# A change to a kernel

A Trainium2 kernel in raw Bass. Each change is traced through the code before it is run; then its result is given, and at the end why.

## The inputs

From the reference program:

~~~python
D_MODEL = 1024
BATCH = 1
SEQ = 512
DEPTH = 1
DEC_BATCH = 8
DEC_SEQ = 8
PAST_LEN = 2048
PAGE_SIZE = 128
SSM_EXPAND = 2
D_INNER = SSM_EXPAND * D_MODEL
SSM_HEAD_DIM = 64
SSM_HEADS = D_INNER // SSM_HEAD_DIM
SSM_GROUPS = 4
SSM_HPG = SSM_HEADS // SSM_GROUPS
SSM_STATE = 128
CONV_WIDTH = 4
CONV_DIM = D_INNER + 2 * SSM_GROUPS * SSM_STATE
SSD_CHUNK = 128
ATTN_HEADS = 16
ATTN_HEAD_DIM = 64
ATTN_WIDTH = ATTN_HEADS * ATTN_HEAD_DIM
KV_HEADS = 2
HEADS_PER_KV = ATTN_HEADS // KV_HEADS
KV_WIDTH = 2 * KV_HEADS * ATTN_HEAD_DIM
CMP_BLOCK = 64
SEL_BLOCK = CMP_BLOCK
SEL_TOPK = 16
SEL_BONUS = 1000.0
WINDOW = 512
WIN_QBLOCK = 128
SEL_QBLOCK = 32
ATTN_SCALE = ATTN_HEAD_DIM ** -0.5
PEER_HEADS = 8
PEER_KEYS = 128
N_EXPERTS = PEER_KEYS * PEER_KEYS
PEER_QDIM = 256
PEER_HALF = PEER_QDIM // 2
PEER_TOPK = 16
PEER_TOKEN_CHUNK = 128
EPS = 1e-6
PROJ_SIZES = (D_INNER, CONV_DIM, SSM_HEADS, ATTN_WIDTH, KV_WIDTH, KV_WIDTH, KV_WIDTH, 3 * ATTN_HEADS, 2 * D_MODEL)
~~~

The reference program's inputs, by name, type and shape:

~~~text
x_prompt: float32 [1, 512, 1024]
x_sample: float32 [8, 8, 1024]
cache_cmp_kv: float32 [1, 160, 128, 2, 2, 64]
cache_sel_kv: float32 [1, 160, 128, 2, 2, 64]
cache_win_kv: float32 [1, 8, 512, 2, 2, 64]
state_ssm: float32 [1, 8, 32, 64, 128]
state_conv: float32 [1, 8, 3, 3072]
page_table: int32 [8, 16]
norm_mix_w: float32 [1, 1024]
w_in: float32 [1, 1024, 9040]
conv_w: float32 [1, 4, 3072]
conv_b: float32 [1, 3072]
dt_bias: float32 [1, 32]
a_log: float32 [1, 32]
d_skip: float32 [1, 32]
ssm_norm_w: float32 [1, 2048]
w_ssm_branch: float32 [1, 2048, 1024]
w_attn_branch: float32 [1, 1024, 1024]
w_out: float32 [1, 1024, 1024]
norm_ffn_w: float32 [1, 1024]
peer_wq: float32 [1, 1024, 2048]
peer_sub_keys: float32 [1, 8, 2, 128, 128]
peer_u: float32 [1, 16384, 1024]
peer_v: float32 [1, 16384, 1024]
final_norm_w: float32 [1024]
~~~

## The kernel

This version passes the check below. Parts that the changes do not touch are left out, as marked.

~~~python
from contextlib import ExitStack
import concourse.bass as bass
from concourse import mybir
F32 = mybir.dt.float32
BF16 = mybir.dt.bfloat16
U32 = mybir.dt.uint32
I32 = mybir.dt.int32
ALU = mybir.AluOpType
ACT = mybir.ActivationFunctionType
AX = mybir.AxisListType
P = 128
D = 1024
SEQ = 512
NB = 8
DS = 8
NS = NB * DS
T = SEQ + NS
# ... lines 18 to 20 left out
HEADS = 32
HP = 64
GROUPS = 4
# ... lines 24 to 27 left out
AH = 16
HD = 64
KVH = 2
HPK = AH // KVH
PAST = 2048
PAGE = 128
NPAGES = PAST // PAGE
WINDOW = 512
CMP = 64
# ... lines 37 to 50 left out
KVW = 2 * KVH * HD
# ... lines 52 to 62 left out
class Link:
    def __init__(self, eng, sem):
        self.eng, self.sem, self.n = eng, sem, 0
    def __call__(self, ins):
        self.n += 1
        ins.then_inc(self.sem, 1)
        self.eng.wait_ge(self.sem, self.n)
def stage_norm(nc, k):
    with ExitStack() as ctx:
        sb = lambda n, s, d=F32: ctx.enter_context(nc.sbuf_tensor(n, s, d))
        sem = lambda n: ctx.enter_context(nc.semaphore(n))
# ... lines 74 to 78 left out
        mean = sb("n_mean", [P, TILES])
# ... lines 80 to 84 left out
        scaled, turned, vec_turned, evacuated, dve_own = (
            sem("n_scaled"), sem("n_turned"), sem("n_vec_turned"), sem("n_evacuated"), sem("n_dve_own"))
        block = ctx.enter_context(nc.Block())
# ... lines 88 to 186 left out
def stage_conv(nc, k):
    with ExitStack() as ctx:
        sb = lambda n, s, d=F32: ctx.enter_context(nc.sbuf_tensor(n, s, d))
        sem = lambda n: ctx.enter_context(nc.semaphore(n))
# ... lines 191 to 201 left out
        state_in, projected, filled, convolved, activated = (
            sem("c_state_in"), sem("c_projected"), sem("c_filled"), sem("c_convolved"), sem("c_activated"))
        turned, dve_own, tailed, tail_turned, padded, written = (
            sem("c_turned"), sem("c_dve_own"), sem("c_tailed"), sem("c_tail_turned"), sem("c_padded"),
            sem("c_written"))
        block = ctx.enter_context(nc.Block())
        per = WB // P
        N = CT_TILES
# ... lines 210 to 214 left out
        def _(sp):
            sp.dma_start(state[:], k.state_conv[0].rearrange("b w c -> (b w) c")).then_inc(state_in, 16)
            for i in range(N // per):
                if i >= NW:
                    sp.wait_ge(projected, per * (i - NW + 1))
                sp.dma_start(wbuf[:, i % NW], w_view(k.w_in, COL_XBC + WB * i, WB)).then_inc(w_in[i % NW], 16)
            sp.wait_ge(tail_turned, N)
            sp.dma_start(k.new_conv_prompt[0, 0], tails[0:3, :]).then_inc(written, 16)
            sp.dma_start(k.new_conv_sample[0].rearrange("b w c -> (b w) c"), tails[3:27, :]).then_inc(written, 16)
            sp.wait_ge(written, 32)
        @block.gpsimd
        def _(pool):
            nc.gpsimd.memset(k.dt[:], 0.0)
            nc.gpsimd.memset(cin_p[:, :, 0:3], 0.0).then_inc(padded, 1)
# ... lines 229 to 331 left out
        sem = lambda n: ctx.enter_context(nc.semaphore(f"{name}_{n}"))
# ... lines 333 to 336 left out
        block = ctx.enter_context(nc.Block())
        @block.sync
        def _(sp):
            for i, (col, width, _, _) in enumerate(blocks):
                if i >= NW:
                    sp.wait_ge(projected, TILES * (i - NW + 1))
                sp.dma_start(wbuf[:, i % NW, :, 0:width], w_view(k.w_in, col, width)).then_inc(w_in[i % NW], 16)
        @block.tensor
        def _(pe):
            for i, (_, width, _, _) in enumerate(blocks):
                pe.wait_ge(w_in[i % NW], 16 * (i // NW + 1))
                for t in range(TILES):
                    n = TILES * i + t
                    if n >= NBANK:
                        pe.wait_ge(stored, n - NBANK + 1)
                    r = rows(t)
                    for kk in range(KD):
                        last = nc.tensor.matmul(k.ps[0:r, n % NBANK, 0:width], k.hT[:, kk, P * t:P * t + r],
                                                wbuf[:, i % NW, kk, 0:width], start=(kk == 0), stop=(kk == KD - 1))
                    last.then_inc(projected, 1)
        @block.scalar
        def _(act):
            for i, (_, width, dst, func) in enumerate(blocks):
                for t in range(TILES):
                    n = TILES * i + t
                    act.wait_ge(projected, n + 1)
                    nc.scalar.activation(dst(t), k.ps[0:rows(t), n % NBANK, 0:width], func).then_inc(stored, 1)
def stage_decays(nc, k):
    with ExitStack() as ctx:
        sb = lambda n, s, d=F32: ctx.enter_context(nc.sbuf_tensor(n, s, d))
        sem = lambda n: ctx.enter_context(nc.semaphore(n))
        shape = [P, TILES, HEADS]
        absx, u, lnw, zero, den = (sb(f"d_{n}", shape) for n in ("absx", "u", "lnw", "zero", "den"))
        abs_done, exp_done, plus_one, ln_done, step_done, summed, negated, exps, own_s = (
            sem(f"d_{n}") for n in ("abs", "exp", "plus_one", "ln", "step", "summed", "negated", "exps", "own"))
        block = ctx.enter_context(nc.Block())
# ... lines 373 to 433 left out
        sb = lambda n, s, d=F32: ctx.enter_context(nc.sbuf_tensor(n, s, d))
        sem = lambda n: ctx.enter_context(nc.semaphore("ss_" + n))
# ... lines 436 to 442 left out
        xdt_done, xde_done, selected, turned, copied, read_out, contributed, updated = (
            sem(n) for n in ("xdt_done", "xde_done", "selected", "turned", "copied", "read_out", "contributed",
                             "updated"))
        block = ctx.enter_context(nc.Block())
# ... lines 447 to 450 left out
        def _(sp):
            for b in range(NB):
                if b >= NH0:
                    sp.wait_ge(h0_out[b % NH0], 16 * (b // NH0))
                sp.dma_start(h0[:, b % NH0], view(k.state_ssm, b)).then_inc(h0_in[b % NH0], 16)
                if b >= 1:
                    sp.wait_ge(updated, 4 * b)
                    sp.dma_start(view(k.new_ssm_sample, b - 1), h0[:, (b - 1) % NH0]).then_inc(h0_out[(b - 1) % NH0], 16)
            sp.wait_ge(updated, 4 * NB)
            sp.dma_start(view(k.new_ssm_sample, NB - 1), h0[:, (NB - 1) % NH0]).then_inc(h0_out[(NB - 1) % NH0], 16)
            for i in range(NH0):
                sp.wait_ge(h0_out[i], 16 * len(range(i, NB, NH0)))
        @block.gpsimd
        def _(pool):
            g = nc.gpsimd
            x3 = k.xnat[0:NS, 4, :].rearrange("p (h q) -> p h q", q=HP)
            o3 = xde[:].rearrange("p (h q) -> p h q", q=HP)
            g.tensor_tensor(o3, x3, by_head(k.dt[0:NS, 4, :], NS, HEADS), ALU.mult).then_inc(xdt_done, 1)
            pool.wait_ge(xdt_done, 1)
            g.tensor_tensor(o3, o3, by_head(k.to_end[0:NS, 4, :], NS, HEADS), ALU.mult).then_inc(xde_done, 1)
            for b in range(NB):
                if b >= 2:
                    pool.wait_ge(contributed, 4 * (b - 1))
                g.tensor_scalar(bsel[:, b % 2, :], k.Bnat[0:NS, 4, :], k.same[:, DS * b:DS * b + 1], 1.0,
                                ALU.mult, ALU.mult).then_inc(selected, 1)
# ... lines 476 to 513 left out
        def _(act):
            for q in range(QUADS):
                act.wait_ge(turned, q + 1)
                if q >= 2:
                    act.wait_ge(read_out, q - 1)
                nc.scalar.copy(h0t[:, q % 2], k.ps[:, q % 2, :].rearrange("p (i n) -> p i n", i=4)).then_inc(copied, 1)
            act.wait_ge(read_out, QUADS)
            for i in range(2):
                last = nc.scalar.copy(k.yt[:, 8 * i:8 * i + 8, :], k.ps[:, 4 + i, :].rearrange("p (f n) -> p f n", f=8))
            last.then_inc(copied, 1)
# ... lines 524 to 538 left out
        sb = lambda n, s, d=F32: ctx.enter_context(nc.sbuf_tensor(n, s, d))
        sem = lambda n: ctx.enter_context(nc.semaphore("s_" + n))
# ... lines 541 to 547 left out
            sem(n) for n in ("scored", "decayed", "exped", "weighted", "diag", "offs", "states", "xdt_done",
                             "xde_done", "dx_done", "y_done", "updated", "own", "h_turned", "h_copied", "h_stored",
                             "squared"))
        block = ctx.enter_context(nc.Block())
        U = TILES * GROUPS
# ... lines 553 to 712 left out
        def _(sp):
            sp.wait_ge(h_copied, 4)
            sp.dma_start(k.new_ssm_prompt[0, 0].rearrange("h p n -> (h p) n").rearrange("(f q) n -> q f n", q=P),
                         hout[:]).then_inc(h_stored, 16)
            sp.wait_ge(h_stored, 16)
def stage_gate(nc, k):
    with ExitStack() as ctx:
        sb = lambda n, s, d=F32: ctx.enter_context(nc.sbuf_tensor(n, s, d))
        sem = lambda n: ctx.enter_context(nc.semaphore("g_" + n))
        ms = sb("g_ms", [P, TILES])
        rstd = sb("g_rstd", [P, TILES])
        mean_done, rooted, scaled, turned, stored, own_s = (
            sem(n) for n in ("mean", "rooted", "scaled", "turned", "stored", "own"))
        block = ctx.enter_context(nc.Block())
# ... lines 727 to 759 left out
        def _(act):
            act.wait_ge(mean_done, 2)
            nc.scalar.activation(rstd[:, 0:4], ms[:, 0:4], ACT.Sqrt).then_inc(rooted, 1)
            nc.scalar.activation(rstd[0:NS, 4:5], ms[0:NS, 4:5], ACT.Sqrt).then_inc(rooted, 1)
            for n in range(1, 4 * TILES, 2):
                act.wait_ge(turned, n + 1)
                store(nc.scalar, n, stored_act)
# ... lines 767 to 781 left out
        sb = lambda n, s, d=F32: ctx.enter_context(nc.sbuf_tensor(f"{name}_{n}", s, d))
        sem = lambda n: ctx.enter_context(nc.semaphore(f"{name}_{n}"))
# ... lines 784 to 789 left out
        gated, projected, sigmoids, merged, own_s = (
            sem(n) for n in ("gated", "projected", "sigmoids", "merged", "own"))
        block = ctx.enter_context(nc.Block())
# ... lines 793 to 795 left out
        def _(sp):
            for i in range(KD // per):
                if i >= NW:
                    sp.wait_ge(projected, per * (i - NW + 1))
                s = i % NW
                sp.dma_start(wg[:, s], w_view(k.w_in, gate_col + WB * i, WB)).then_inc(w_in[s], 16)
                for dst, src in load_w(wp[:, s], w, WB * i, WB):
                    sp.dma_start(dst, src).then_inc(w_in[s], 16)
# ... lines 804 to 823 left out
        def _(act):
            for m in range(KD):
                b = 3 * (m % 2)
                act.wait_ge(projected, m + 1)
                if m >= 2:
                    act.wait_ge(merged, m - 1)
                nc.scalar.activation(sig[:, m % 2, 0:SEQ], k.ps[:, b, :], ACT.Sigmoid)
                nc.scalar.activation(sig[:, m % 2, SEQ:T], k.ps[:, b + 2, 0:NS], ACT.Sigmoid).then_inc(sigmoids, 1)
# ... lines 832 to 852 left out
        sem = lambda n: ctx.enter_context(nc.semaphore("q_" + n))
# ... lines 854 to 857 left out
        block = ctx.enter_context(nc.Block())
# ... lines 859 to 865 left out
        def _(sp):
            for i, (cols, _, _) in enumerate(jobs):
                if i >= NW:
                    sp.wait_ge(projected, i - NW + 1)
                for g in range(KVH):
                    sp.dma_start(wbuf[:, i % NW, :, g, :], w_view(k.w_in, cols(g), HD)).then_inc(w_in[i % NW], 16)
        @block.tensor
        def _(pe):
            for i in range(len(jobs)):
                s, b = i % NW, 2 * (i % 4)
                pe.wait_ge(w_in[s], 32 * (i // NW + 1))
                if i >= 4:
                    pe.wait_ge(stored, i - 3)
                for bank, cols in ((k.ps[:, b, :], slice(0, SEQ)), (k.ps[:, b + 1, 0:NS], slice(SEQ, T))):
                    for f in range(KD):
                        last = nc.tensor.matmul(bank, wbuf[:, s, f].rearrange("p g d -> p (g d)"), k.hT[:, f, cols],
                                                start=(f == 0), stop=(f == KD - 1))
                last.then_inc(projected, 1)
        @block.scalar
        def _(act):
            for i, (_, dst, scale) in enumerate(jobs):
                b = 2 * (i % 4)
                act.wait_ge(projected, i + 1)
                nc.scalar.activation(dst[:, 0:SEQ], k.ps[:, b, :], ACT.Copy, scale=scale)
                nc.scalar.activation(dst[:, SEQ:T], k.ps[:, b + 1, 0:NS], ACT.Copy, scale=scale).then_inc(stored, 1)
# ... lines 891 to 893 left out
def stage_cmp_prompt(nc, k):
    with ExitStack() as ctx:
        sb = lambda n, s, d=F32: ctx.enter_context(nc.sbuf_tensor("cp_" + n, s, d))
        sem = lambda n: ctx.enter_context(nc.semaphore("cp_" + n))
        N = NCMP_P
        ind = sb("ind", [P, 4, AH, N])
# ... lines 900 to 902 left out
        kcT = sb("kcT", [P, N])
# ... lines 904 to 908 left out
        pT = sb("pT", [P, 4, P])
        consts, means, mean_copied, scored, weighed, turned, turned_copied, out_done, stored, own_s, pool_s, exped, shifted = (
            sem(n) for n in ("consts", "means", "mean_copied", "scored", "weighed", "turned", "turned_copied",
                             "out_done", "stored", "own", "pool", "exped", "shifted"))
        written = sem("written")
        block = ctx.enter_context(nc.Block())
        @block.sync
        def _(sp):
# ... lines 917 to 924 left out
            old = k.cache_win_kv[0].rearrange("b t g c d -> b t (g c d)")
# ... lines 926 to 931 left out
        def _(pool):
# ... lines 933 to 936 left out
            own(g.affine_select(out=ind[:], in_=ind[:], compare_op=ALU.is_ge, fill=0.0, base=0, pattern=pat,
                                channel_multiplier=1))
            own(g.affine_select(out=ind[:], in_=ind[:], compare_op=ALU.is_ge, fill=0.0, base=CMP - 1,
                                pattern=[[-P, 4], [0, AH], [CMP, N]], channel_multiplier=-1))
            own(g.memset(seen[:], 1.0))
            own(g.affine_select(out=seen[:], in_=seen[:], compare_op=ALU.is_ge, fill=0.0, base=-(CMP - 1),
                                pattern=[[P, 4], [-CMP, N]], channel_multiplier=1))
            own(g.tensor_scalar(unseen[:], seen[:], -NEG, NEG, ALU.mult, ALU.add))
            own(g.memset(own_head[:], 1.0))
            own(g.affine_select(out=own_head[:], in_=own_head[:], compare_op=ALU.is_ge, fill=0.0, base=0,
                                pattern=[[-N, HPK], [-N * HPK, KVH]], channel_multiplier=1))
            g.affine_select(out=own_head[:], in_=own_head[:], compare_op=ALU.is_ge, fill=0.0, base=N - 1,
                            pattern=[[N, HPK], [N * HPK, KVH]], channel_multiplier=-1).then_inc(consts, 1)
# ... lines 950 to 985 left out
        def _(act):
            for t in range(4):
                act.wait_ge(shifted, t + 1)
                nc.scalar.activation(s[:, t], s[:, t], ACT.Exp).then_inc(exped, 1)
        @block.vector
        def _(dve):
# ... lines 992 to 1001 left out
            last.then_inc(mean_copied, 1)
            three = [P, AH, N]
            wide = lambda a: a.rearrange("p (h a) -> p h a", a=1).broadcast_to(three)
            over = lambda a: a.rearrange("p (a n) -> p a n", a=1).broadcast_to([P, HPK, N])
            for t in range(4):
                dve.wait_ge(scored, t + 1)
# ... lines 1008 to 1012 left out
                v.tensor_tensor(s[:, t], s[:, t], wide(m[:, t, :]), ALU.subtract).then_inc(shifted, 1)
            for t in range(4):
                dve.wait_ge(exped, t + 1)
                for g in range(KVH):
                    half = s[:, t, HPK * g:HPK * g + HPK, :]
# ... lines 1018 to 1022 left out
                v.tensor_tensor(s[:, t], s[:, t], wide(den[:, t, :]), ALU.mult).then_inc(weighed, 1)
            for t in range(4):
                dve.wait_ge(turned, t + 1)
                v.tensor_copy(pT[:, t, :], k.ps[:, 0, 0:P]).then_inc(turned_copied, 1)
# ... lines 1027 to 1030 left out
def stage_attn_prompt(nc, k):
    with ExitStack() as ctx:
        sb = lambda n, s, d=F32: ctx.enter_context(nc.sbuf_tensor("ap_" + n, s, d))
        sem = lambda n: ctx.enter_context(nc.semaphore("ap_" + n))
        NPB = 3
        pbuf = sb("p", [P, NPB, SEQ])
        pT = sb("pT", [P, 2, SEQ])
        nmax = sb("nmax", [P, 4 * 2 * AH])
# ... lines 1039 to 1051 stand in the diff
            def score(u):
                t, br, g, j = units[u]
                kT = k.ksT if br == 1 else k.kwT
                part = slice(HD * g, HD * g + HD)
                if u >= 3:
                    pe.wait_ge(exped, u - 2)
                n = P * (t + 1)
                mm(k.ps[:, u % 3, 0:n], k.qT[part, j, P * t:P * t + P], kT[part, 0:n], start=True, stop=False,
                   skip_group_check=True)
                mm(k.ps[:, u % 3, n - P:n], k.identb[:], k.causal[:], start=False, stop=True,
                   skip_group_check=True).then_inc(scored, 1)
            def turn(u):
                t = units[u][0]
                pe.wait_ge(exped, u + 1)
                if u >= 2:
                    pe.wait_ge(copied, u - 1)
                for kt in range(t + 1):
                    last = nc.tensor.transpose(k.ps[:, 3 + u % 2, kt * P:kt * P + P], pbuf[:, u % NPB, kt * P:kt * P + P],
                                               k.ident[:])
                last.then_inc(turned, 1)
            def value(u):
                t, br, g, j = units[u]
                pe.wait_ge(copied, u + 1)
                gr = u // HPK
                if j == 0 and gr >= 2:
                    pe.wait_ge(weighted, gr - 1)
                for kt in range(t + 1):
                    last = mm(k.ps[:, 5 + gr % 2, j * HD:j * HD + HD], pT[:, u % 2, kt * P:kt * P + P],
                              v_of(k.kv[:, kt, :], br, g), start=(kt == 0), stop=(kt == t))
                last.then_inc(valued, 1)
# ... lines 1082 to 1093 stand in the diff
                if 1 <= i <= U:
# ... lines 1095 to 1104 stand in the diff
            own = Link(dve, own_s)
            def top(u):
                n = P * (units[u][0] + 1)
                dve.wait_ge(scored, u + 1)
                v.tensor_reduce(nmax[:, u:u + 1], k.ps[:, u % 3, 0:n], AX.X, ALU.max, negate=True).then_inc(maxed, 1)
            def copy(u):
                n = P * (units[u][0] + 1)
                dve.wait_ge(turned, u + 1)
                if u >= 2:
                    dve.wait_ge(valued, u - 1)
                v.tensor_copy(pT[:, u % 2, 0:n], k.ps[:, 3 + u % 2, 0:n]).then_inc(copied, 1)
            def weigh(gr):
# ... lines 1117 to 1120 left out
                dve.wait_ge(valued, HPK * (gr + 1))
                oo = o[:, gr % 2, :].rearrange("p (j d) -> p j d", d=HD)
                v.tensor_tensor(oo, k.ps[:, 5 + gr % 2, :].rearrange("p (j d) -> p j d", d=HD), by_head(w, P),
                                ALU.mult).then_inc(weighted, 1)
                dve.wait_ge(weighted, gr + 1)
                dst = k.onat[:, t, :].rearrange("p (j g d) -> p j g d", g=KVH, d=HD)[:, :, g, :]
                if gr:
                    dve.wait_ge(added, gr)
                v.tensor_tensor(dst, dst, oo, ALU.add).then_inc(added, 1)
            for i in range(U + 4):
                if i < U:
                    top(i)
                if 1 <= i <= U:
                    copy(i - 1)
                if i >= 4 and (i - 4) % HPK == HPK - 1:
# ... lines 1136 to 1146 stand in the diff
                if u >= NPB:
# ... lines 1148 to 1220 stand in the diff
            own(g.affine_select(out=group[:], in_=group[:], compare_op=ALU.is_ge, fill=0.0, base=7,
                                pattern=[[8, 16], [0, 8]], channel_multiplier=-1))
# ... lines 1223 to 1228 left out
            for lo in (0, HD):
                half = slice(lo, lo + HD)
                own(g.affine_select(out=k.step_mask[half], in_=k.step_mask[half], compare_op=ALU.is_ge, fill=NEG,
                                    base=0, pattern=[[-HPK, DS]], channel_multiplier=1))
                own(g.affine_select(out=k.old_mask[half], in_=k.old_mask[half], compare_op=ALU.is_ge, fill=NEG,
                                    base=HPK - 1, pattern=[[HPK, DS]], channel_multiplier=-1))
            for b in range(NB):
                own(g.tensor_copy(k.new_mask[:, b, DS * b:DS * b + DS], k.step_mask[:]))
            g.memset(k.qb[:], 0.0).then_inc(consts, 1)
# ... lines 1238 to 1258 stand in the diff
            mm(k.ps[:, 5, 0:NB * N], group[:].rearrange("p a c -> p (a c)"), s[:].rearrange("p b n -> p (b n)"),
# ... lines 1260 to 1280 stand in the diff
                for b in range(NB):
# ... lines 1282 to 1294 stand in the diff
            own(v.tensor_reduce(m[:], sc, AX.X, ALU.max))
            v.tensor_tensor(s[:], sc, wide(m[:]), ALU.subtract).then_inc(shifted, 1)
            dve.wait_ge(exped, 1)
            own(v.tensor_reduce(den[:], s[:], AX.X, ALU.add))
            own(v.reciprocal(den[:], den[:]))
# ... lines 1300 to 1306 stand in the diff
            own(v.tensor_tensor(pick[:, :, 0:N], k.ps[:, 5, 0:NB * N].rearrange("p (b n) -> p b n", n=N), over, ALU.add))
# ... lines 1308 to 1314 left out
                own(last)
# ... lines 1316 to 1322 stand in the diff
                last = v.tensor_copy(k.acc[:, 4 * i:4 * i + 4, :], k.ps[:, i, :].rearrange("p (b c) -> p b c", b=4))
            own(last)
def stage_attn_sample(nc, k):
    with ExitStack() as ctx:
        sb = lambda n, s, d=F32: ctx.enter_context(nc.sbuf_tensor("as_" + n, s, d))
        sem = lambda n: ctx.enter_context(nc.semaphore("as_" + n))
        WPAGES = WINDOW // PAGE
        AHEAD = 3
        pages = k.pages
# ... lines 1332 to 1345 stand in the diff
                             "own", "acc_turned", "stored", "p_turned"))
        block = ctx.enter_context(nc.Block())
        U = 2 * NB
        npg = lambda u: NPAGES if u % 2 == 0 else WPAGES
        def page(u, i):
            return pages[:, (u // 2) % 2, i, :] if u % 2 == 0 else wpages[:, (u // 2) % 2, i, :]
        turns, index = [], {}
        for step in range(U + 1):
            todo = [("k", step, i) for i in range(npg(step) // 4)] if step < U else []
# ... lines 1355 to 1360 left out
        @block.sync
# ... lines 1362 to 1372 stand in the diff
                b = u // 2
                if u % 2 == 0:
                    pool.wait_ge(page_in[b % 2], 16 * NPAGES * (b // 2 + 1))
                else:
                    pool.wait_ge(wpage_in[b % 2], 16 * (b // 2 + 1))
                if u >= 2:
                    pool.wait_ge(turned, copies_before("k", index["k", u - 2, npg(u) // 4 - 1]))
                src = pages[:, b % 2] if u % 2 == 0 else wpages[:, b % 2]
                src = src.rearrange("p i (g c d) -> p i g c d", g=KVH, c=2)
                dst = packed[:, u % 2, 0:npg(u), :].rearrange("p i (g d) -> p i g d", g=KVH)
                for g in range(KVH):
# ... lines 1384 to 1386 left out
        def _(pe):
# ... lines 1388 to 1392 left out
            def keys(u):
                b = u // 2
                pe.wait_ge(packed_done, u + 1)
                for i in range(npg(u) // 4):
# ... lines 1397 to 1401 left out
                    last.then_inc(turned, 1)
# ... lines 1403 to 1408 left out
                mm(k.ps[:, 6, 0:NS], k.qb[:, b], new[:, SEQ:T], start=True, stop=True).then_inc(scored, 1)
            def values(u):
                pe.wait_ge(exped, u + 1)
# ... lines 1412 to 1523 left out
def stage_out(nc, k):
    with ExitStack() as ctx:
        sb = lambda n, s, d=F32: ctx.enter_context(nc.sbuf_tensor("o_" + n, s, d))
        sem = lambda n: ctx.enter_context(nc.semaphore("o_" + n))
# ... lines 1528 to 1534 left out
        ss, mean, root, rstd = (sb(n, [P, TILES]) for n in ("ss", "mean", "root", "rstd"))
        w_in = [sem("w_in0"), sem("w_in1")]
        x_in = [sem(f"x_in{t}") for t in range(TILES)]
        row_in, projected, added, squared, averaged, rooted, normed, turned, copied, parted, own_s, pool_s, written = (
            sem(n) for n in ("row_in", "projected", "added", "squared", "averaged", "rooted", "normed", "turned",
                             "copied", "parted", "own", "pool", "written"))
        block = ctx.enter_context(nc.Block())
# ... lines 1542 to 1587 left out
            def copy(t):
                r = rows(t)
                act.wait_ge(turned, t + 1)
                for i in range(2):
                    src = k.ps[:, 4 + 2 * (t % 2) + i, :].rearrange("p (f n) -> p f n", f=4)[:, :, 0:r]
                    last = nc.scalar.copy(k.hT[:, 4 * i:4 * i + 4, P * t:P * t + r], src)
                last.then_inc(copied, 1)
# ... lines 1595 to 1625 left out
        def _(pool):
            g = nc.gpsimd
            own = Link(pool, pool_s)
            for t in range(TILES):
                r = rows(t)
                pool.wait_ge(normed, t + 1)
                own(g.tensor_copy(part[0:r, 0, t], h[0:r, t]))
                own(g.tensor_tensor(rest[0:r, t], h[0:r, t], part[0:r, 0, t], ALU.subtract))
                own(g.tensor_copy(part[0:r, 1, t], rest[0:r, t]))
                own(g.tensor_tensor(rest[0:r, t], rest[0:r, t], part[0:r, 1, t], ALU.subtract))
                g.tensor_copy(part[0:r, 2, t], rest[0:r, t]).then_inc(parted, 1)
class LoopLink:
    def __init__(self, eng, sem, it, per_body, passed):
        self.eng, self.sem, self.it, self.per_body, self.passed, self.n = eng, sem, it, per_body, passed, 0
# ... lines 1640 to 1672 left out
        last = v.tensor_tensor(k.hit[:, c], one, io, ALU.is_equal)
# ... lines 1674 to 1676 left out
        last = v.tensor_tensor(k.hit[:, c], k.hit[:, c], where, ALU.mult)
    own(last)
    own(v.tensor_reduce(k.pick[:], k.hit[:], AX.X, ALU.add))
    own(v.scalar_tensor_tensor(out=k.expert[:, h, :], in0=k.pick[:, 0], scalar=float(PKEYS), in1=k.pick[:, 1],
                               op0=ALU.mult, op1=ALU.add))
# ... lines 1682 to 1692 left out
        last = nc.tensor.transpose(k.ps[:, 6, n * P:n * P + P], src[:].rearrange("p h k -> p (h k)"), k.ident[:])
# ... lines 1694 to 1696 left out
        sb = lambda n, s, d=F32: ctx.enter_context(nc.sbuf_tensor("r_" + n, s, d))
        sem = lambda n: ctx.enter_context(nc.semaphore("r_" + n))
# ... lines 1699 to 1702 left out
        qT = sb("qT", [P, 2, T])
# ... lines 1704 to 1711 left out
        block = ctx.enter_context(nc.Block())
        @block.sync
        def _(sp):
            sp.dma_start(sk[:], k.peer_sub_keys[0].rearrange("h c k d -> k (h c) d")).then_inc(sk_in, 16)
            for i in range(HC):
                if i >= NW:
                    sp.wait_ge(projected, i - NW + 1)
                sp.dma_start(wbuf[:, i % NW], w_view(k.peer_wq, P * i, P)).then_inc(w_in[i % NW], 16)
        @block.gpsimd
        def _(pool):
            own = Link(pool, pool_s)
            own(nc.gpsimd.iota(iota[:], pattern=[[1, TOPK]], base=0, channel_multiplier=0))
            own(nc.gpsimd.tensor_copy(k.iotaf[:], iota[:]))
            nc.gpsimd.memset(s[NS:P, :, TILES - 1, :], 0.0).then_inc(iota_done, 1)
            for i in range(HC):
                pool.wait_ge(s_copied, i + 1)
                pool.dma_start(k.scores_dram[:, :, i, :].rearrange("t p n -> p t n"), s[:, i % NS_BUF, 1:TILES, :]).then_inc(
                    s_out[i % NS_BUF], 16)
            for i in range(NS_BUF):
                pool.wait_ge(s_out[i], 16 * (HC // NS_BUF))
# ... lines 1732 to 1807 left out
def stage_experts(nc, k):
    with ExitStack() as ctx:
        sb = lambda n, s, d=F32: ctx.enter_context(nc.sbuf_tensor("e_" + n, s, d))
        sem = lambda n: ctx.enter_context(nc.semaphore("e_" + n))
        G, NU, NV, B = 32, 16, 16, 4
# ... lines 1813 to 1820 left out
        RING = 32
        wz = sb("wz", [P, 32 * (RING + 1)])
        ss, mean, root, rstd = (sb(n, [P, 1]) for n in ("ss", "mean", "root", "rstd"))
# ... lines 1824 to 1829 left out
            sem(n) for n in ("consts", "row_in", "x1_in", "s_in", "y_out", "staged", "spread", "dotted", "gelud", "weighed",
                             "summed", "added", "squared", "averaged", "rooted", "scaled", "y_done", "own", "pool", "shifted",
                             "exped", "routed", "routes_turned", "passed_sp", "passed_pool", "passed_dve"))
# ... lines 1833 to 1898 left out
        def _(pe):
# ... lines 1900 to 1910 left out
            def sum_v(it, n, q):
# ... lines 1912 to 1917 left out
                for i in range(2):
                    for b in range(B):
                        t = B * q + b
                        at = 31 + 32 * (t % RING) - q
# ... lines 1922 to 1937 left out
        def _(dve):
# ... lines 1939 to 1941 left out
            def weigh(it, q):
                dve.wait_ge(gelud, it * BATCHES + q + 1)
                dve.wait_ge(summed, it * BATCHES + q + 1 - RING // B + SUM0)
                at = 31 + 32 * (B * q % RING)
# ... lines 1946 to 1994 left out
        def _(act):
# ... lines 1996 to 2002 left out
            def body(it, n):
                for q in range(n // B):
# ... lines 2005 to 2010 left out
                    if n == P and q == 22:
                        act.wait_ge(shifted, it + 1)
                        a.activation(k.best[:], k.best[:], ACT.Exp).then_inc(exped, 1)
                act.wait_ge(added, it + 1 + ONE0)
                a.activation(junk[:], x1[:], ACT.Square, accum_out=ss[:]).then_inc(squared, 1)
                act.wait_ge(averaged, it + 1)
                a.activation(root[:], mean[:], ACT.Sqrt).then_inc(rooted, 1)
            stage(0, 0)
            in_turn(act, body)
def build(nc, k):
    with ExitStack() as ctx:
# ... lines 2022 to 2033 left out
        with ExitStack() as attn:
# ... lines 2035 to 2042 left out
            stage_branch(nc, k, "ba", COL_BG + D, k.w_attn_branch, HPK, load_head_rows,
                         lambda f: k.oT[:, f, 0:SEQ], lambda f: k.oT[:, f, SEQ:T], True)
# ... lines 2045 to 2049 left out
def clear_semaphores(nc):
    free = sorted(nc.free_semaphores)
    assert free == list(range(free[0], free[-1] + 1))
    with nc.Block() as block:
        @block.gpsimd
# ... lines 2055 to 2060 stand in the diff
    k.identb, k.later, k.causal = sb("identb", [P, P], BF16), sb("later", [P, P], BF16), sb("causal", [P, P], BF16)
    k.same, k.cum_s, k.later_s = sb("same", [NS, NS]), sb("cum_s", [NS, NS]), sb("later_s", [NS, NS], BF16)
# ... lines 2063 to 2079 left out
def allocate_attn(nc, k, ctx):
    sb = lambda n, s, d=F32: ctx.enter_context(nc.sbuf_tensor(n, s, d))
    k.qT = sb("qT", [P, HPK, T])
    k.ksT, k.kwT = sb("ksT", [P, T]), sb("kwT", [P, T])
    k.kv = sb("kv", [P, TILES, 3 * KVW])
    k.gates = sb("gates", [P, TILES, 3 * AH])
# ... lines 2086 to 2091 stand in the diff
    k.acc = sb("acc", [P, NB, P])
    k.sel_bias = sb("sel_bias", [P, NB, NSEL])
# ... lines 2094 to 2096 left out
def allocate_peer(nc, k, ctx):
    sb = lambda n, s, d=F32: ctx.enter_context(nc.sbuf_tensor(n, s, d))
    k.top = sb("top", [P, 2, TOPK])
    k.at, k.atf = sb("at", [P, 2, TOPK], U32), sb("atf", [P, 2, TOPK])
    k.cand = sb("cand", [P, TOPK * TOPK])
    k.pos, k.half, k.halff = sb("pos", [P, TOPK], U32), sb("half", [P, 2, TOPK], U32), sb("halff", [P, 2, TOPK])
# ... lines 2103 to 2154 left out
~~~

## The check

Each version is built for the chip and then run in the instruction-level simulator with its race detector on. The run must end, and the outputs must be finite and agree with the reference within bounds. A version can fail by a data race, a semaphore race, a deadlock, NaN or inf, wrong values, a read of memory that it has not written, or a refusal by the build. The simulator fills memory that was never written with NaN and refuses most reads of bytes that still belong to an earlier tile.

## Change 1, to the kernel above

~~~diff
--- before.py
+++ after.py
@@ -1039,13 +1039,37 @@
         ssum = sb("ssum", [P, 4 * 2 * AH])
         wgt = sb("wgt", [P, 4, HPK])
         o = sb("o", [P, 2, 512])
-        scored, maxed, exped, turned, copied, valued, weighted, added, oturned, ostored, own_s = (
-            sem(n) for n in ("scored", "maxed", "exped", "turned", "copied", "valued", "weighted", "added", "oturned",
-                             "ostored", "own"))
+        NQ = NPAGES // 4
+        ind = sb("ind", [P, NQ, 32])
+        AHEAD = 2
+        page_in = [sem("page_in0"), sem("page_in1")]
+        scored, maxed, exped, turned, copied, valued, weighted, added, filled, emptied, own_s = (
+            sem(n) for n in ("scored", "maxed", "exped", "turned", "copied", "valued", "weighted", "added", "filled",
+                             "emptied", "own"))
+        table_in, meant, ind_set, ind_done, passed = (sem(n) for n in ("table_in", "meant", "ind_set", "ind_done", "passed"))
         block = ctx.enter_context(nc.Block())
         units = [(t, br, g, j) for t in range(4) for br in (1, 2) for g in range(KVH) for j in range(HPK)]
         U = len(units)
-        GR = U // HPK
+        bank7 = [(24, "mean", 0), (40, "mean", 1), (46, "turn", 0), (50, "turn", 1), (56, "mean", 2), (70, "mean", 3),
+                 (78, "turn", 2), (82, "turn", 3), (86, "mean", 4), (97, "mean", 5), (106, "mean", 6), (110, "turn", 4),
+                 (114, "turn", 5), (119, "mean", 7), (U + 1, "turn", 6), (U + 1, "turn", 7)]
+        @block.sync
+        def _(sp):
+            sp.sem_inc(meant, AHEAD)
+            sp.dma_start(k.page_row[:], k.page_table.rearrange("b n -> (b n)").rearrange("(a n) -> a n", a=1)).then_inc(table_in, 16)
+            sp.wait_ge(table_in, 16)
+            with sp.Fori(0, NB // 2) as pair:
+                for half in range(2):
+                    hold(sp, meant, pair * 2 + half - 1 + AHEAD, passed)
+                    load_pages(sp, k, k.cache_cmp_kv, half, pair * 2 + half, page_in[half])
+        @block.gpsimd
+        def _(pool):
+            own = Link(pool, ind_set)
+            own(nc.gpsimd.memset(ind[:], 1.0 / CMP))
+            own(nc.gpsimd.affine_select(out=ind[:], in_=ind[:], compare_op=ALU.is_ge, fill=0.0, base=0,
+                                        pattern=[[P, NQ], [-CMP, 32]], channel_multiplier=1))
+            nc.gpsimd.affine_select(out=ind[:], in_=ind[:], compare_op=ALU.is_ge, fill=0.0, base=CMP - 1,
+                                    pattern=[[-P, NQ], [CMP, 32]], channel_multiplier=-1).then_inc(ind_done, 1)
         @block.tensor
         def _(pe):
             mm = nc.tensor.matmul
@@ -1082,12 +1106,19 @@
             def turn_out(n):
                 t, i = n // 2, n % 2
                 pe.wait_ge(added, 4 * t + 4)
-                if n >= 1:
-                    pe.wait_ge(ostored, n)
                 for j in range(4):
                     last = nc.tensor.transpose(k.ps[:, 7, j * P:j * P + P],
                                                k.onat[:, t, (4 * i + j) * P:(4 * i + j) * P + P], k.ident[:])
-                last.then_inc(oturned, 1)
+                last.then_inc(filled, 1)
+            def average(b):
+                pe.wait_ge(page_in[b % 2], 16 * NPAGES * (b // 2 + 1))
+                if b == 0:
+                    pe.wait_ge(ind_done, 1)
+                for i in range(NQ):
+                    for c in range(4):
+                        last = mm(k.ps[32 * c:32 * c + 32, 7, 0:KVW], ind[:, i, :], k.pages[:, b % 2, NQ * c + i, :],
+                                  start=(i == 0), stop=(i == NQ - 1))
+                last.then_inc(filled, 1)
             for i in range(U + 2):
                 if i < U:
                     score(i)
@@ -1095,10 +1126,11 @@
                     turn(i - 1)
                 if i >= 2:
                     value(i - 2)
-                if i % 32 in (14, 18) and i >= 32:
-                    turn_out(2 * (i // 32 - 1) + (i % 32 == 18))
-            turn_out(6)
-            turn_out(7)
+                for n, (at, what, which) in enumerate(bank7):
+                    if at == i:
+                        if n:
+                            pe.wait_ge(emptied, n)
+                        (turn_out if what == "turn" else average)(which)
         @block.vector
         def _(dve):
             v = nc.vector
@@ -1136,11 +1168,16 @@
                     weigh((i - 4) // HPK)
         @block.scalar
         def _(act):
-            def store(n):
-                t, i = n // 2, n % 2
-                act.wait_ge(oturned, n + 1)
-                nc.scalar.copy(k.oT[:, 4 * i:4 * i + 4, P * t:P * t + P],
-                               k.ps[:, 7, :].rearrange("p (j n) -> p j n", j=4)).then_inc(ostored, 1)
+            def empty(n):
+                _, what, which = bank7[n]
+                act.wait_ge(filled, n + 1)
+                if what == "turn":
+                    t, i = which // 2, which % 2
+                    nc.scalar.copy(k.oT[:, 4 * i:4 * i + 4, P * t:P * t + P],
+                                   k.ps[:, 7, :].rearrange("p (j n) -> p j n", j=4)).then_inc(emptied, 1)
+                else:
+                    act.sem_inc(meant, 1)
+                    nc.scalar.copy(k.means[:, which, :], k.ps[:, 7, 0:KVW]).then_inc(emptied, 1)
             for u in range(U):
                 n = P * (units[u][0] + 1)
                 act.wait_ge(maxed, u + 1)
@@ -1148,73 +1185,57 @@
                     act.wait_ge(turned, u - NPB + 1)
                 nc.scalar.activation(pbuf[:, u % NPB, 0:n], k.ps[:, u % 3, 0:n], ACT.Exp, bias=nmax[:, u:u + 1],
                                      accum_out=ssum[:, u:u + 1]).then_inc(exped, 1)
-                if u % 32 in (13, 17) and u >= 32:
-                    store(2 * (u // 32 - 1) + (u % 32 == 17))
-            store(6)
-            store(7)
+                for n7, (at, _, _) in enumerate(bank7):
+                    if at == u + 1:
+                        empty(n7)
+            for n7, (at, _, _) in enumerate(bank7):
+                if at > U:
+                    empty(n7)
 def hold(eng, sem, value, passed):
     eng.wait_ge(sem, value)
     eng.sem_inc(passed, 1)
-def page_loop(nc, sp, k, cache, pages, page_in, free, page_row):
+def load_pages(sp, k, cache, buf, sample, page_in):
     rows_of = cache[0].rearrange("n p g c d -> n p (g c d)")
-    n_pool = rows_of.shape[0]
-    with sp.Fori(0, NB // 2) as pair:
-        for half in range(2):
-            if free is not None:
-                free(pair, half)
-            for pg in range(NPAGES):
-                at = (pair * 2 + half) * NPAGES + pg
-                page = sp.value_load(page_row[0:1, bass.ds(at, 1)], min_val=0, max_val=n_pool - 1)
-                sp.dma_start(pages[:, half, pg, :], rows_of[bass.ds(page, 1)].rearrange("a p c -> p (a c)")).then_inc(
-                    page_in[half], 16)
+    for pg in range(NPAGES):
+        page = sp.value_load(k.page_row[0:1, bass.ds(sample * NPAGES + pg, 1)], min_val=0, max_val=rows_of.shape[0] - 1)
+        sp.dma_start(k.pages[:, buf, pg, :], rows_of[bass.ds(page, 1)].rearrange("a p c -> p (a c)")).then_inc(page_in, 16)
 def stage_cmp_sample(nc, k):
     with ExitStack() as ctx:
         sb = lambda n, s, d=F32: ctx.enter_context(nc.sbuf_tensor("cs_" + n, s, d))
         sem = lambda n: ctx.enter_context(nc.semaphore("cs_" + n))
         N = NCMP_S
-        AHEAD = 2
-        pages = k.pages
-        ind = sb("ind", [P, NPAGES, N])
-        kmean, vmean = sb("kmean", [N, NB, P]), sb("vmean", [N, NB, P])
+        kmean = sb("kmean", [P, NB, P])
         kcT = sb("kcT", [P, NB, N])
+        wide_p = sb("wide_p", [P, NB, P])
         s = sb("s", [P, NB, N])
         m = sb("m", [P, NB])
         den = sb("den", [P, NB])
         pick = sb("pick", [P, NB, NSEL])
         force = sb("force", [P, NSEL])
         top = sb("top", [P, NB, 8])
-        pT = sb("pT", [N, NB, P])
+        pT = sb("pT", [P, NB, P])
         group = sb("group", [P, 16, 8])
-        passed = sem("passed")
-        page_in = [sem("page_in0"), sem("page_in1")]
-        table_in, gate_in, consts, pool_s, own_s, meant, mean_copied, turned, turned_copied, scored, exped, shifted = (
-            sem(n) for n in ("table_in", "gate_in", "consts", "pool", "own", "meant", "mean_copied", "turned",
-                             "turned_copied", "scored", "exped", "shifted"))
+        gate_in, consts, pool_s, own_s, packed, turned, turned_copied, scored, exped, shifted = (
+            sem(n) for n in ("gate_in", "consts", "pool", "own", "packed", "turned", "turned_copied", "scored", "exped",
+                             "shifted"))
         weighed, imported, p_turned, p_copied, valued, qb_done = (
             sem(n) for n in ("weighed", "imported", "p_turned", "p_copied", "valued", "qb_done"))
         block = ctx.enter_context(nc.Block())
         @block.sync
         def _(sp):
-            sp.sem_inc(meant, AHEAD)
-            sp.dma_start(k.page_row[:], k.page_table.rearrange("b n -> (b n)").rearrange("(a n) -> a n", a=1)).then_inc(table_in, 16)
             gates = k.gates_dram.rearrange("(b t) (h c) -> t h b c", t=DS, c=3)
             for g in range(KVH):
                 for t in range(DS):
                     r0 = (g * DS + t) * HPK
                     sp.dma_start(k.grow[r0:r0 + HPK], gates[t, g * HPK:(g + 1) * HPK]).then_inc(gate_in, 16)
-            sp.wait_ge(table_in, 16)
-            def free(pair, half):
-                hold(sp, meant, pair * 2 + half - 1 + AHEAD, passed)
-            page_loop(nc, sp, k, k.cache_cmp_kv, pages, page_in, free, k.page_row)
+            with sp.Fori(0, 1) as zero:
+                for b in range(2):
+                    load_pages(sp, k, k.cache_sel_kv, b, zero + b, k.page_in[b])
         @block.gpsimd
         def _(pool):
             g = nc.gpsimd
             own = Link(pool, pool_s)
-            own(g.memset(ind[:], 1.0 / CMP))
-            own(g.affine_select(out=ind[:], in_=ind[:], compare_op=ALU.is_ge, fill=0.0, base=0,
-                                pattern=[[P, NPAGES], [-CMP, N]], channel_multiplier=1))
-            own(g.affine_select(out=ind[:], in_=ind[:], compare_op=ALU.is_ge, fill=0.0, base=CMP - 1,
-                                pattern=[[-P, NPAGES], [CMP, N]], channel_multiplier=-1))
+            own(g.memset(wide_p[:], 0.0))
             own(g.memset(group[:], 1.0))
             own(g.affine_select(out=group[:], in_=group[:], compare_op=ALU.is_ge, fill=0.0, base=0,
                                 pattern=[[-8, 16], [0, 8]], channel_multiplier=1))
@@ -1238,21 +1259,15 @@
         @block.tensor
         def _(pe):
             mm = nc.tensor.matmul
+            pe.wait_ge(packed, 1)
+            for b in range(NB):
+                last = nc.tensor.transpose(k.ps[:, 2 + b // 4, (b % 4) * P:(b % 4) * P + P], kmean[:, b], k.ident[:])
+                if b % 4 == 3:
+                    last.then_inc(turned, 1)
             pe.wait_ge(consts, 1)
             pe.wait_ge(qb_done, 1)
             for b in range(NB):
-                pe.wait_ge(page_in[b % 2], 16 * NPAGES * (b // 2 + 1))
-                if b >= 2:
-                    pe.wait_ge(mean_copied, b - 1)
-                for pg in range(NPAGES):
-                    last = mm(k.ps[0:N, b % 2, 0:KVW], ind[:, pg, :], pages[:, b % 2, pg, :], start=(pg == 0),
-                              stop=(pg == NPAGES - 1))
-                last.then_inc(meant, 1)
-                pe.wait_ge(mean_copied, b + 1)
-                if b >= 2:
-                    pe.wait_ge(turned_copied, b - 1)
-                nc.tensor.transpose(k.ps[:, 2 + b % 2, 0:N], kmean[:, b], k.ident[0:N, 0:N]).then_inc(turned, 1)
-                pe.wait_ge(turned_copied, b + 1)
+                pe.wait_ge(turned_copied, b // 4 + 1)
                 last = mm(k.ps[:, 4, b * N:b * N + N], k.qb[:, b], kcT[:, b, :], start=True, stop=True)
             last.then_inc(scored, 1)
             pe.wait_ge(weighed, 1)
@@ -1260,21 +1275,29 @@
                start=True, stop=True).then_inc(imported, 1)
             pe.wait_ge(weighed, 2)
             for b in range(NB):
-                last = nc.tensor.transpose(k.ps[0:N, 6 + b // 4, (b % 4) * P:(b % 4) * P + P], s[:, b, :], k.ident[:])
+                last = nc.tensor.transpose(k.ps[:, 6 + b // 4, (b % 4) * P:(b % 4) * P + P], wide_p[:, b, :], k.ident[:])
             last.then_inc(p_turned, 1)
             pe.wait_ge(p_copied, 1)
             for b in range(NB):
                 last = mm(k.ps[:, b // 4, (b % 4) * P:(b % 4) * P + P], pT[:, b, :],
-                          vmean[:, b], start=True, stop=True)
+                          k.means[:, b, :].rearrange("p (g c d) -> p g c d", g=KVH, c=2)[:, :, 1, :], start=True, stop=True)
             last.then_inc(valued, 1)
         @block.scalar
         def _(act):
+            for i in range(2):
+                act.wait_ge(turned, i + 1)
+                nc.scalar.copy(kcT[:, 4 * i:4 * i + 4, :].rearrange("p b (c n) -> p b c n", c=4),
+                               k.ps[:, 2 + i, :].rearrange("p (b c n) -> p b c n", b=4, c=4)[:, :, :, 0:8]).then_inc(
+                    turned_copied, 1)
             act.wait_ge(shifted, 1)
             nc.scalar.activation(s[:], s[:], ACT.Exp).then_inc(exped, 1)
         @block.vector
         def _(dve):
             v = nc.vector
             own = Link(dve, own_s)
+            for g in range(KVH):
+                last = v.tensor_copy(kmean[:, :, HD * g:HD * g + HD], k.means[:, :, 2 * HD * g:2 * HD * g + HD])
+            last.then_inc(packed, 1)
             dve.wait_ge(consts, 1)
             for g in range(KVH):
                 part = slice(HD * g, HD * g + HD)
@@ -1282,13 +1305,6 @@
                     last = v.tensor_copy(k.qb[part, b].rearrange("p (g t j) -> p g t j", g=KVH, t=DS)[:, g],
                                          k.qT[part, :, SEQ + DS * b:SEQ + DS * b + DS].rearrange("p j t -> p t j"))
             last.then_inc(qb_done, 1)
-            for b in range(NB):
-                dve.wait_ge(meant, AHEAD + b + 1)
-                both = k.ps[0:N, b % 2, 0:KVW].rearrange("n (g c d) -> n g c d", g=KVH, c=2)
-                v.tensor_copy(kmean[:, b].rearrange("n (g d) -> n g d", g=KVH), both[:, :, 0, :])
-                v.tensor_copy(vmean[:, b].rearrange("n (g d) -> n g d", g=KVH), both[:, :, 1, :]).then_inc(mean_copied, 1)
-                dve.wait_ge(turned, b + 1)
-                v.tensor_copy(kcT[:, b, :], k.ps[:, 2 + b % 2, 0:N]).then_inc(turned_copied, 1)
             dve.wait_ge(scored, 1)
             sc = k.ps[:, 4, 0:NB * N].rearrange("p (b n) -> p b n", n=N)
             wide = lambda a: a.rearrange("p (b a) -> p b a", a=1).broadcast_to([P, NB, N])
@@ -1300,7 +1316,10 @@
             v.tensor_tensor(s[:], s[:], wide(den[:]), ALU.mult).then_inc(weighed, 1)
             dve.wait_ge(imported, 1)
             dve.wait_ge(gate_in, 16 * DS * KVH)
-            v.tensor_tensor(s[:], s[:], wide(k.grow[:, :, 0]), ALU.mult).then_inc(weighed, 1)
+            gate = k.grow[:, :, 0].rearrange("p (b a) -> p b a", a=1).broadcast_to([P, NB, 8])
+            for c in range(4):
+                last = v.tensor_tensor(wide_p[:, :, 32 * c:32 * c + 8], s[:, :, 8 * c:8 * c + 8], gate, ALU.mult)
+            last.then_inc(weighed, 1)
             over = force[:, 0:N].rearrange("p (a n) -> p a n", a=1).broadcast_to([P, NB, N])
             last_force = force[:, N:NSEL].rearrange("p (a n) -> p a n", a=1).broadcast_to([P, NB, 1])
             v.tensor_copy(pick[:, :, N:NSEL], last_force)
@@ -1316,7 +1335,7 @@
             own(v.tensor_scalar(k.sel_bias[:], pick[:], 0.1 * NEG, NEG, ALU.is_gt, ALU.mult))
             dve.wait_ge(p_turned, 1)
             for i in range(2):
-                last = v.tensor_copy(pT[:, 4 * i:4 * i + 4, :], k.ps[0:N, 6 + i, :].rearrange("n (b p) -> n b p", b=4))
+                last = v.tensor_copy(pT[:, 4 * i:4 * i + 4, :], k.ps[:, 6 + i, :].rearrange("n (b p) -> n b p", b=4))
             last.then_inc(p_copied, 1)
             dve.wait_ge(valued, 1)
             for i in range(2):
@@ -1332,14 +1351,14 @@
         wpages = sb("wpages", [P, 2, WPAGES, KVW])
         kT = sb("kT", [P, 2, PAST])
         s = sb("s", [P, 2, PAST + NS])
-        pT = sb("pT", [P, NPAGES + 1, P])
+        pT = k.qT[:].rearrange("p j n -> p (j n)")[:, 0:(NPAGES + 1) * P].rearrange("p (i n) -> p i n", n=P)
         nmax = sb("nmax", [P, 2 * NB])
         ssum = sb("ssum", [P, 2 * NB])
         wgt = sb("wgt", [P, 2 * NB])
         packed = k.onat[:].rearrange("p a b -> p (a b)").rearrange("p (u i c) -> p u i c", u=2, i=NPAGES)
         packed_done = sem("packed")
         passed = sem("passed")
-        page_in = [sem("page_in0"), sem("page_in1")]
+        page_in = k.page_in
         wpage_in = [sem("wpage_in0"), sem("wpage_in1")]
         turned, k_copied, p_copied, scored, masked, maxed, exped, valued, added, own_s, acc_turned, stored, p_turned = (
             sem(n) for n in ("turned", "k_copied", "p_copied", "scored", "masked", "maxed", "exped", "valued", "added",
@@ -1362,11 +1381,16 @@
         def _(sp):
             old = k.cache_win_kv[0].rearrange("b (i p) g c d -> b p i (g c d)", p=P)
             sp.sem_inc(valued, AHEAD)
-            def free(pair, half):
-                hold(sp, valued, (pair * 2 + half) * 2 - 2 + AHEAD, passed)
-                sp.dma_start(wpages[:, half], old[bass.ds(pair * 2 + half, 1)].rearrange("a p i c -> p (a i) c")).then_inc(
+            def load_window(sample, half):
+                sp.dma_start(wpages[:, half], old[bass.ds(sample, 1)].rearrange("a p i c -> p (a i) c")).then_inc(
                     wpage_in[half], 16)
-            page_loop(nc, sp, k, k.cache_sel_kv, pages, page_in, free, k.page_row)
+            load_window(0, 0)
+            load_window(1, 1)
+            with sp.Fori(1, NB // 2) as pair:
+                for half in range(2):
+                    hold(sp, valued, pair * 4 + half * 2 - 2 + AHEAD, passed)
+                    load_window(pair * 2 + half, half)
+                    load_pages(sp, k, k.cache_sel_kv, half, pair * 2 + half, page_in[half])
         @block.gpsimd
         def _(pool):
             for u in range(U):
@@ -2055,6 +2079,7 @@
         def _(pool):
             pool.sem_clear(range(free[0], free[-1] + 1))
 def allocate(nc, k, ctx):
+    k.page_in = [ctx.enter_context(nc.semaphore(f"page_in{i}")) for i in range(2)]
     sb = lambda n, s, d=F32: ctx.enter_context(nc.sbuf_tensor(n, s, d))
     k.ps = ctx.enter_context(nc.psum_tensor("ps", [P, 8, 512], F32))
     k.ident, k.ones, k.cum = sb("ident", [P, P]), sb("ones", [P, P]), sb("cum", [P, P])
@@ -2086,6 +2111,7 @@
     k.oT = sb("oT", [P, HPK, T])
     k.onat = sb("onat", [P, 4, AH * HD])
     k.pages = sb("pages", [P, 2, NPAGES, KVW])
+    k.means = sb("means", [P, NB, KVW])
     k.page_row = sb("page_row", [1, NB * NPAGES], I32)
     k.grow = sb("grow", [P, NB, 3])
     k.qb = sb("qb", [P, NB, P])
~~~

### Trace

1. The hunks in order.
- stage_attn_prompt setup: `ind` [P,4,32], local `page_in`, `filled`/`emptied`, `meant`, `ind_set`, `ind_done`, and the schedule `bank7`; a sync block loads compressed pages and a pool block builds `ind`.
- Its PE: `turn_out` loses its own wait; `average` fills bank 7, and the schedule drives both.
- Its scalar engine: `empty(n)` writes `k.oT` or `k.means`.
- `load_pages` replaces `page_loop`.
- stage_cmp_sample: `kmean` [P,8,128], `wide_p`, `pT` [P,8,128]; averaging and `vmean` go away; banks 2 and 3 hold key transposes; sync preloads selected pages for samples 0 and 1.
- stage_attn_sample: `pT` is a view of `k.qT`; `page_in` is `k.page_in`; the loop starts at pair 1.
- allocate: two long-lived semaphores; allocate_attn: `k.means`, 8192 bytes per partition.

2. The indicator. `ind[p,i,n]` stays 1/64 where 128i + p - 64n >= 0 and 63 - 128i + 64n - p >= 0, so n = (128i+p)//64. For i = 0..3, n runs 0..7 and columns 8..31 are zero. `average` uses page `NQ * c + i`, so partition 32c+n holds block 8c+n. c=3, i=3 is page 15, blocks 30 and 31. All 128 output partitions are written and the spare ones are zero. The pool operations are linked through `ind_set`, and PE waits `ind_done` at b == 0.

3. Do four interleaved accumulation groups in bank 7 spoil each other? Issue order is (i=0; c=0..3), then i=1 and on, each c with `start=(i == 0)`. The Trainium skill's PSUM page says that on trn2 a first_mm clears bits over the bank times the written 32-partition quadrants. Each group has its own quadrant, 0, 32, 64 or 96, so c=1 leaves the bits of c=0 alone. The output start partitions are legal column tiles and 256 fp32 columns fit the bank. Previous contents of the columns written are replaced, not added to.

4. Bank 7 handoff. Event n: PE waits `emptied` >= n for n >= 1, fills, and increments `filled`; scalar waits `filled` >= n+1, copies, and increments `emptied`. Entries 14 and 15 both stand at 129: PE reaches i=129 in `range(U + 2)`, and scalar runs them after its loop under `at > U`. The largest earlier position is 119, met by `at == u + 1`. All 16 events match one to one on both engines.

5. Can the schedule deadlock? Scalar at event `at` has issued exp(at-1). PE at i = at needs exped >= at-2 for score, exped >= at for `turn(at-1)`, and copied >= at-1 for `value(at-2)`; DVE makes that copy at iteration at-1, with scored >= at. None needs exp(at). `turn_out` for t needs added >= 4t+4, produced by weigh(4t+3) at DVE iteration 32t+35. Positions 46, 78 and 110 are past 35, 67 and 99. For t=3, DVE iteration 131 has no `top` or `copy` and needs valued 128, issued by PE at i=129 before the turn. No cycle appears.

6. Page loads in the prompt stage. `meant` starts at 2. b=0 waits for 1, b=1 for 2, b=2 for 3, b=7 for 8. The third count comes after `empty(0)` waited for `filled` 1, so the reads of pages buffer 0 are complete. `act.sem_inc(meant, 1)` stands before the copy on the sequencer. Is it premature? It releases only `k.pages`, already consumed by matmuls whose completion raised `filled`; bank 7 itself is released by `emptied` on the copy. Average 2 at 56 needs event 0 at 24; average 7 at 119 needs averages 0..5, the last at 97. Loads cannot starve.

7. Do increments of two loads mix? PE waits 256 on `page_in[0]` for b=0, and b=2 loads are issued only after average 0. Each threshold is the full total of the issued DMAs, so no partial-count hazard remains. `page_row` is waited for through `table_in` before `value_load`.

8. Key path in stage_cmp_sample. DVE copies `means[:, :, 2*HD*g : +64]` into `kmean`, columns 0..63 and 64..127, so every byte is written; `packed` follows. PE turns samples 0..3 into bank 2 and 4..7 into bank 3, incrementing at b = 3 and 7. Scalar reads [P,4,4,8] and writes the `kcT` view [P,4,4,8], putting slot 32c+n at 8c+n. PE waits `turned_copied` 1 for b<4 and 2 after. The scalar waits for `turned` need only `packed`, so the moved `qb_done` wait closes no loop.

9. Value path. Pool zeroes `wide_p` before `consts`, and DVE has waited for `consts`. DVE's writes cover 32c..32c+7 and the rest stays zero. Its read of `s` follows `imported`, which PE raises only after `weighed` 1, so its own write has landed. Four multiplies end in one increment of `weighed`; the engine's queue is strict FIFO. PE waits 2, transposes to banks 6 and 7, DVE fills 128-partition `pT`, and K=128 meets `means` with zero weights on unused slots. `s` is no longer gated in place, and its only later printed reader is `wide_p`.

10. Is the value operand legal? `rearrange(...)[:, :, 1, :]` is [128,2,64] with step 128 over g, against a flat [128,128] output. Both hold 128 elements per partition and the partition comes from dim 0. The Trainium skill does not say whether a builder demands equal ranks; a small doubt stays.

11. Preload across the stage boundary. Sync writes `k.pages` for samples 0 and 1 in stage_cmp_sample, where PE no longer reads pages. Each `k.page_in` gets 16·16 = 256. In stage_attn_sample, pool waits 256·(b//2+1): 256 for b=0,1, and 1024 for b=6,7 after pairs 1..3. `clear_semaphores` covers only `nc.free_semaphores`; `k.page_in` is held by the outer context, so late increments are not cleared. The contiguity assert depends on the allocator's order, which is not printed; these two are taken first in `allocate`. The calls in `build` that fix stage order are left out.

12. Buffer release in stage_attn_sample. The hold for b=2 is 4+0-2+3 = 5, meaning two real values, units 0 and 1; the last is 12+2-2+3 = 15, twelve real values, units through sample 5, before sample 7 reuses buffer 1. The old expression gives the same numbers. Windows 0 and 1 go into fresh slots and count 16 each.

13. The `pT` view needs 17·128 = 2176 of 8·576 = 4608 elements. `qT` is read for `qb` in the previous stage; printed score code in the sample stage reads `k.qb`. Any other reads of `qT` there would fall in left-out lines.

14. Space. stage_attn_sample gains 8192 and drops 8704 bytes. stage_cmp_sample gains 8192, drops a 2048-byte `ind` and both 4096-byte means, and adds 4096 twice plus wider uses of existing columns. Other stages living with the attention buffers gain 8192, and their totals cannot be formed from the printed lines.

15. Weighing. No certain fault was found. The riskiest new access is the interleaved quadrant accumulation in bank 7, closed by the separate outputs `k.ps[32 * c:32 * c + 32, 7, 0:KVW]` and by `pe.wait_ge(emptied, n)`. Remaining doubt lies with a builder refusal over rank, space or semaphore contiguity. The forecast is a pass.

Verdict before the run: it passes the check (chance of passing: 77 in 100).

### Result

The version passed the check.

## Why change 1 passed

A near version failed with a data race:

~~~text
RaceCondition: Single-core race (core 0)
WRITE(pages) without proper synchronization with prior op READ(pages) which is PE instruction #2570, but this WRITE is only synchronized with PE instructions through #2564. The current op is SDMA packets on HWDGE queue of SP (qSPDynamicHW) engines 0,1,2,3,4,5,6,7,8,9,10,11,12,13,14,15 (#124 on engine 0).
Prior Instruction I-6675 :  PE Matmult wait:S[ap_ind_done]>=1 out=[dt.float32@ps_set+3584:[[4096, 32], [1, 256]]] in=[dt.float32@pages_set:[[8192, 128], [1, 256]], dt.float32@ap_ind_set:[[128, 128], [1, 32]]] start_tensor_calc=True stop_tensor_calc=False tile_size=(128, 32) tile_position=(0, 0) 
[cut]
~~~

From that version to this one:

~~~diff
--- before.py
+++ after.py
@@ -1120,5 +1120,4 @@
                                   start=(i == 0), stop=(i == NQ - 1))
                 last.then_inc(filled, 1)
-                pe.sem_inc(meant, 1)
             for i in range(U + 2):
                 if i < U:
@@ -1178,4 +1177,5 @@
                                    k.ps[:, 7, :].rearrange("p (j n) -> p j n", j=4)).then_inc(emptied, 1)
                 else:
+                    act.sem_inc(meant, 1)
                     nc.scalar.copy(k.means[:, which, :], k.ps[:, 7, 0:KVW]).then_inc(emptied, 1)
             for u in range(U):
~~~

The easiest place to break is the reuse of `k.pages`. The sync queue may overwrite half 0 for sample 2 once `hold` sees `meant` >= 3, that is AHEAD = 2 plus one increment. In this version scalar's `empty(n)` first does `act.wait_ge(filled, n + 1)`. `filled` is raised by `last.then_inc(filled, 1)`, attached to the final matmul of `average`, and only then comes `act.sem_inc(meant, 1)`. The Trainium skill's PSUM page supplies the rule: an engine-attached update fires on completion, while a sequencer instruction waits only for earlier ones to be dispatched. Its TensorE page adds that matmuls complete in program order, so the last one covers all 16.

The near version put `pe.sem_inc(meant, 1)` after the matmuls. Its message shows a page WRITE from SP's queue against READ(pages) by PE #2570, ordered only through #2564. The matmul waits for `ap_ind_done` and writes `ps_set+3584`, which is 7*512, bank 7; it is the first of `average(0)`. The two differing hunks move the increment from PE's own stream to behind scalar's wait on the completion count. Standing before the copy is harmless, since that copy reads only bank 7, which `emptied` releases.

On a chip. No chip run of this version is shown, and a pass in the simulator leaves that open.

The trace in hindsight. The forecast was right. Step 6 decided it: pages are released only after "`empty(0)` waited for `filled` 1". Step 14 is false at "Other stages living with the attention buffers gain 8192": stage_attn_prompt also gains `ind`, 4*32*4 = 512 bytes, so 8704. Step 9's "strict FIFO" states queue order, and together with the one increment on the last multiply it shows that all four multiplies have landed. Steps 11 to 13 lean partly on left-out lines: stage order, where `valued` rises in the sample stage, and other readers of `qT`. The pass settles for this check the doubts on operand rank, space, semaphore contiguity and the `pT` view. Step 15 ranked bank 7 riskiest; the near run failed on `k.pages`.

To carry over. When a buffer-release increment is moved between engines or detached from the last matmul, check that it is attached to that matmul or to a later matmul or transpose, or stands behind a wait on its completion or an explicit drain; a bare `sem_inc` later in PE's stream does not show that PE has finished reading.
